# A change to a kernel

A Trainium2 kernel in raw Bass. Each change is traced through the code before it is run; then its result is given, and at the end why.

## The inputs

From the reference program:

~~~python
D_MODEL = 1024
BATCH = 1
SEQ = 512
DEPTH = 2
GRID_W = 64
CTX_LEN = 256
N_EVEN = (DEPTH + 1) // 2
N_ODD = DEPTH // 2
RMS_EPS = 1e-6
POOL_WIDTH = D_MODEL // 2
POOL_WINDOWS = (2, 4, 8, 16)
POOL_GROUP = POOL_WIDTH // len(POOL_WINDOWS)
HG_WIDTH = D_MODEL // 2
HG_HEAD_DIM = 128
HG_HEADS = HG_WIDTH // HG_HEAD_DIM
HG_CHUNK = 64
AB_IN = POOL_WIDTH + 5 * HG_WIDTH
AB_MIX = POOL_WIDTH + HG_WIDTH
ATT_HEAD_DIM = 128
ATT_HEADS = D_MODEL // ATT_HEAD_DIM
ATT_KV_HEADS = 2
ATT_GROUP = ATT_HEADS // ATT_KV_HEADS
ATT_IN = (ATT_HEADS + 2 * ATT_KV_HEADS) * ATT_HEAD_DIM
Q_BLOCK = 128
ROPE_THETA = 10000.0
FFN_HIDDEN = ((8 * D_MODEL + 3 * 256 - 1) // (3 * 256)) * 256
F32 = jnp.float32
N_A_LAYERS = DEPTH // 2
N_B_LAYERS = DEPTH - N_A_LAYERS
GATED_NORM_EPS = 1e-5
SSM_EXPAND = 2
SSM_D_INNER = SSM_EXPAND * D_MODEL
SSM_HEAD_DIM = 64
SSM_N_HEADS = SSM_D_INNER // SSM_HEAD_DIM
SSM_N_GROUPS = 8
SSM_D_STATE = 128
SSM_CONV = 4
SSM_CHUNK = 128
FFN_DIM = 2816
def setup_inputs(seed=0):
    out = dict(first_inputs(seed))
    for name, value in second_inputs(seed + 1).items():
        if name != "x":
            out[name + "_2"] = value
    return out
def setup_inputs(seed=0):
    import zlib
    import numpy as np
    out = dict(_drawn_inputs(seed))
    spreads = {}
    factors = {'norm_g': 2.796,
     'hg_lower': 8.0,
     'hg_onorm_g': 8.0,
     'att_qnorm_g': 8.0,
     'att_knorm_g': 8.0,
     'a_norm_2': 4.427,
     'ssm_conv_b_2': 4.906,
     'ssm_d_2': 200.0,
     'ssm_norm_2': 6.759,
     'kv_norm_2': 8.0,
     'b_norm_2': 8.0,
     'ffn_norm_2': 6.104}
    for name, (base, spread) in spreads.items():
        noise = np.random.default_rng([zlib.crc32(name.encode()), seed]).standard_normal(out[name].shape)
        drawn = base * np.exp(spread * noise) if base else spread * noise
        out[name] = __import__('jax').numpy.asarray(drawn.astype(out[name].dtype))
    for name, factor in factors.items():
        out[name] = (out[name] * factor).astype(out[name].dtype)
    return out
~~~

## The kernel

This version passes the check below. Parts that the changes do not touch are left out, as marked.

~~~python
import numpy as np
import concourse.bass as bass
from concourse import mybir
from contextlib import ExitStack
P = 128
D = 1024
ND = D // P
TL, TC = 512, 256
TA = TL + TC
HID = 2816
NH = HID // P
EPS = 1e-6
GEPS = 1e-5
RAW, SPL = 4, 2
KC = 11
NBANK = 4
# ... lines 17 to 21 left out
NG = 8
NSH = 32
SCALE = float(P) ** -0.5
# ... lines 25 to 27 left out
for _name, _w in (("ada_b", 96), ("norm_g", 64), ("pool_scale", 4), ("hg_lower", 16), ("onorm", 1), ("qn", 1), ("kn", 1),
                  ("a_norm", 8), ("conv_w", 128), ("conv_b", 32), ("ssm_norm", 16), ("d_skip", 16), ("kv_norm", 8),
                  ("b_norm", 8), ("ffn_norm", 16), ("ffn_conv", 264), ("final_norm", 8), ("dt_bias", 1), ("a_log", 1), ("c", 16)):
    VEC[_name] = (_n, _w)
    _n += _w
# ... lines 33 to 39 stand in the diff
NCST = _n
STOP = None
LN_EXP = "natural_log_exp_and_others"
def upto(taken, n, seed=0):
    return taken[0], taken[1] + n + seed
class Counts:
    def __init__(self, make):
        self.make, self.sems, self.at = make, {}, {}
# ... lines 48 to 53 left out
def build(nc, xT, ctxT, cvec, vecs, cst, ada0n, ada0, ada1, w_ab_in, w_ab_out, w_pool, w_f0u, w_f0d, w_att_in, w_att_out,
# ... lines 55 to 58 left out
    with ctx:
# ... lines 60 to 69 left out
        K = 1024
# ... lines 71 to 81 left out
        ones = seq("ones", [P, P])
        ident = seq("ident", [P, P])
# ... lines 84 to 86 left out
        epsv = seq("epsv", [P, 4])
# ... lines 88 to 93 left out
        ps = [two[i // 2][:, 512 * (i % 2):512 * (i % 2) + 512] for i in range(8)]
        def V(name, i=0, n=1):
            a, w = VEC[name]
            return vec[:, a + i:a + i + n]
# ... lines 98 to 100 left out
        def arena(name, shape, off, dt=f32):
            return at(name, shape, A0 + off, dt)
# ... lines 103 to 112 left out
        cnt = Counts(lambda n: ctx.enter_context(nc.semaphore(n)))
# ... lines 114 to 116 left out
        chunk_done = cnt.take("chunk_done", 0)[0]
        mm_free = cnt.take("mm_free", 0)[0]
        const_in = cnt.take("const_in", 0)[0]
        phase_in = cnt.take("phase_in", 0)[0]
# ... lines 121 to 124 left out
        def astep(ins):
            steps["act"] += 1
            ins.then_inc(act_step, 1)
            nc.scalar.wait_ge(act_step, steps["act"])
# ... lines 129 to 133 left out
        def sig(eng, ins, taken, n=1):
            sent[taken] = sent.get(taken, 0) + n
            ins.then_inc(taken[0], n)
            eng.wait_ge(*upto(taken, sent[taken]))
# ... lines 138 to 140 left out
            def __init__(self):
                phases.append(self)
            def sp(self, sp): pass
            def pool(self, pool): pass
            def act(self, act): pass
            def dve(self, dve): pass
            def pe(self, pe): pass
        def loaded(n_dmas):
            progress["phase_in"] += n_dmas
            return 16 * progress["phase_in"]
# ... lines 151 to 153 left out
        class Side:
            def sp(self, sp, i, j): pass
            def act_first(self, act): pass
            def dve_first(self, dve): pass
            def act(self, act, i, q): pass
            def dve(self, dve, i, q): pass
            def pe(self, pe, i, n): pass
        class Gemm(Phase):
# ... lines 162 to 187 left out
            def sp(self, sp):
                def turn(i, a):
# ... lines 190 to 197 left out
            def pool(self, pool):
                def turn(i, a):
# ... lines 200 to 215 left out
            def pe(self, pe):
# ... lines 217 to 220 left out
                def first_pair():
                    pe.wait_ge(split_done, RAW + self.chunk0 + SPL)
                    lat = (self.rhs, lambda n: ps[self.bank(n)][:, 0:self.t])
# ... lines 224 to 236 left out
                def turn(i, a):
# ... lines 238 to 299 left out
            def all_read(self):
# ... lines 301 to 403 left out
            def __init__(self, t=TL, acc=None, bufs=None, bank=6, name="sq", between=()):
                self.n, self.bank, self.between = t, bank, between
                self.acc, self.bufs = wk[0] if acc is None else acc, wk[2:4] if bufs is None else bufs
                self.sq_ready, self.sq_added, self.sq_summed = cnt.take(f"{name}_ready", ND), cnt.take(f"{name}_added", ND - 2), cnt.take(f"{name}_summed", 1)
                self.done = upto(self.sq_summed, 1)
# ... lines 409 to 412 left out
            def act(self, act, t, src):
                if t >= 3:
                    act.wait_ge(*upto(self.sq_added, t - 2))
                nc.scalar.activation(self.buf(t), src, ACT.Square, scale=1.0 / 32).then_inc(self.sq_ready[0], 1)
# ... lines 417 to 430 left out
            def __init__(self):
                self.sum = SquareSum()
                self.rstd_ready = cnt.take("rstd_ready", 1)
                self.done = upto(self.rstd_ready, 1)
# ... lines 435 to 438 left out
            def act(self, g, act, t):
                if t == 0:
                    nc.scalar.preload_act_table_set(LN_EXP)
                act.wait_ge(*g.tile_read(t))
                self.sum.act(act, t, x[:, t])
            def pe(self, pe, t):
                self.sum.pe(pe, t)
# ... lines 446 to 479 left out
            def pe(self, pe, t):
                if t < ND - 1:
                    self.sum.pe(pe, t)
# ... lines 483 to 501 left out
            def pe(self, pe, t):
                self.sum.pe(pe, t)
# ... lines 504 to 532 left out
            def __init__(self, gain, next_gain):
                super().__init__(gain)
                self.next_gain = next_gain
                self.hi, self.lo = cnt.take("h_hi_ready", ND), cnt.take("h_lo_ready", ND)
# ... lines 537 to 573 left out
            def __init__(self, gain):
                super().__init__(gain)
                self.csum = SquareSum(TC, csq[2], csq, 7, "csq")
                self.c_rstd = cnt.take("c_rstd", 1)
# ... lines 578 to 588 left out
            def pe(self, pe, t):
                self.sum.pe(pe, t)
                self.csum.pe(pe, t)
# ... lines 592 to 596 left out
            def __init__(self, dst, t, r=None):
                self.dst, self.t, self.sum = dst, t, SquareSum(t)
                self.r = (rstd if r is None else r)[:, 0:t]
                self.rstd_ready = cnt.take("rstd_ready", 1)
                self.done = upto(self.rstd_ready, 1)
# ... lines 602 to 609 left out
            def pe(self, pe, t):
                self.sum.pe(pe, t)
# ... lines 612 to 638 left out
            def pe(self, pe):
                for k in range(self.nt):
                    pe.wait_ge(self.sq_ready[0], self.sq_ready[1] + k + 1)
                    nc.tensor.matmul(ps[6][:, 0:self.t], ones[:], self.bufs[k % 2][:, 0:self.t], start=k == 0,
                                     stop=k == self.nt - 1).then_inc(self.sq_summed[0], 1)
        class Apply(Phase):
# ... lines 645 to 653 left out
            def dve(self, dve):
# ... lines 655 to 657 left out
                for k in range(self.nt + 1):
# ... lines 659 to 661 left out
                    if k >= 1:
# ... lines 663 to 665 left out
                        if self.shift:
                            ins = nc.vector.scalar_tensor_tensor(self.lo(q), src, self.shift(q), hi, ALU.add, ALU.subtract)
# ... lines 668 to 670 left out
            def act(self, act):
                for k in range(self.nt):
                    act.wait_ge(self.scaled[0], self.scaled[1] + k + 1)
                    bias = self.shift(k) if self.shift else 0.0
                    sig(nc.scalar, nc.scalar.activation(self.hi(k), wk[k % 2][:, 0:self.t], ACT.Identity, bias=bias), self.hi_ready)
        class Residual(Phase):
            def __init__(self, xt, yt, nt, t, gain, rms, gate=None):
                super().__init__()
                self.x, self.y, self.nt, self.t, self.gain, self.rms, self.gate = xt, yt, nt, t, gain, rms, gate
                self.scaled, self.added = cnt.take("y_scaled", nt), cnt.take("x_added", nt)
# ... lines 681 to 699 left out
            def __init__(self, name, off):
                self.raw = [arena(f"{name}_raw{i}", [P, D], off + 4 * K * i) for i in range(2)]
                self.c = arena(f"{name}_c", [P, 2, D], off + 8 * K)
                self.junk = [arena(f"{name}_junk{i}", [P, D], off + (16 + 4 * i) * K) for i in range(2)]
        class AdaC(Phase):
            def __init__(self, bufs, gate):
                super().__init__()
                self.bufs, self.gate = bufs, gate
                self.c_in, self.c_ready = cnt.take("c_in", 32), cnt.take("c_ready", 1)
            def sp(self, sp):
                if self.gate:
                    sp.wait_ge(*self.gate)
                for v in range(2):
                    sp.dma_start(self.bufs.c[:, v], cvec[v:v + 1, :].to_broadcast([P, D])).then_inc(self.c_in[0], 16)
            def act(self, act):
                act.wait_ge(*upto(self.c_in, 32))
                sig(nc.scalar, nc.scalar.activation(self.bufs.c[:, :], self.bufs.c[:, :], ACT.Silu), self.c_ready)
# ... lines 717 to 719 left out
            def __init__(self, w, layer, bufs):
                self.w, self.layer, self.bufs, self.m0, self.col = w, layer, bufs, 32 * layer, 16 - 16 * layer
# ... lines 722 to 731 left out
            def __init__(self, rows, first, per, until):
                self.rows, self.first, self.per, self.until = rows, first, per, until
            def sp(self, sp, i, a, j):
                pair = RAW * i + j - 3
                if 0 <= pair < RAW * self.until:
                    for q in range(2):
                        self.rows.load(sp, self.first + 2 * pair + q, q)
# ... lines 739 to 888 left out
            def pe(self, pe, i, n):
                if (i, n) == (7, 1):
                    pe.wait_ge(*upto(self.folded, ND))
                    nc.tensor.matmul(ps[6][:], ones[:], self.acc, start=True, stop=True).then_inc(self.sum[0], 1)
# ... lines 893 to 1027 left out
        LAT, CTX = slice(TC, TA), slice(0, TC)
# ... lines 1029 to 1050 left out
            def __init__(self):
                super().__init__()
                self.val = loaded(2)
                self.diff, self.lb = cnt.take("lb_diff", 1), cnt.take("lb_ready", 1)
# ... lines 1055 to 1063 left out
            def act(self, act):
                act.wait_ge(self.diff[0], self.diff[1] + 1)
                sig(nc.scalar, nc.scalar.activation(lbv, small[:, 24:32], ACT.Sigmoid), self.lb)
        class Windows:
            def __init__(self, edges):
                self.edges = edges
                self.ready = cnt.take("pool_y", 4)
# ... lines 1071 to 1105 left out
        class Hgrn(Phase):
# ... lines 1107 to 1136 left out
            def chunks(self, *use):
                return self.slot(*use)[:, 0:TA].rearrange("p (c t) -> p c t", c=NCH)
# ... lines 1139 to 1154 left out
            def order(self, d):
                return [1, 0, 5, 4, 3, 2] if d else list(range(NCH))
            def sp(self, sp):
                sp.wait_ge(*upto(self.windows.ready, 4))
                sp.dma_start(p_w[:, :, :], w_pool).then_inc(phase_in, 16)
# ... lines 1160 to 1258 left out
            def act(self, act):
# ... lines 1260 to 1277 left out
                for h in range(HEADS + 1):
# ... lines 1279 to 1299 left out
                    if t >= 0:
                        act.wait_ge(*self.ready("sum", t))
                        sig(nc.scalar, nc.scalar.activation(sq, self.slot("sum", t)[:, 0:TA], ACT.Ln, scale=1.0 / P, bias=epsv[:, 0:1]), self.sum_read)
                        nc.scalar.activation(sq, sq, ACT.Exp, scale=-0.5).then_inc(self.rstd[0], 1)
# ... lines 1304 to 1309 left out
            def dve(self, dve):
# ... lines 1311 to 1335 left out
                def mask(h, l):
# ... lines 1337 to 1339 left out
                    nc.vector.copy_predicated(hg_a[h % 2][:, :, :], m, self.chunks("level", h, l)).then_inc(self.masked[0], 1)
                dve.wait_ge(*self.gate)
                queries(0)
                dve.wait_ge(phase_in, self.windows.edges)
# ... lines 1344 to 1393 left out
        def y_evac(dst, cdst=None):
            def act(g, act, i, a):
                for n in range(g.per):
# ... lines 1397 to 1402 left out
                    ins.then_inc(mm_free, 1)
            return act
        class Swiglu:
            def __init__(self, t, hi_buf, lo_buf):
                self.t, self.hi_buf, self.lo_buf = t, hi_buf, lo_buf
                self.silu, self.gated, self.hi = cnt.take("silu_ready", NH), cnt.take("swiglu_gated", NH), cnt.take("hid_hi_ready", NH)
# ... lines 1409 to 1421 left out
            def dve(self, g, dve, i, a):
                for q in range(2):
                    val = g.out(2 * q + 1)
                    dve.wait_ge(chunk_done, g.tile(i, 2 * q + 1))
                    dve.wait_ge(self.silu[0], self.silu[1] + 2 * i + q + 1)
                    nc.vector.tensor_tensor(val, wk[q][:, 0:self.t], val, ALU.mult).then_inc(self.gated[0], 1)
                    dve.wait_ge(self.hi[0], self.hi[1] + 2 * i + q + 1)
# ... lines 1429 to 1502 stand in the diff
                self.gate, self.val = gate, loaded(2)
            def sp(self, sp):
                sp.wait_ge(*self.gate)
                for name, dst in (("cos2", r2_cos), ("sin2", r2_sin)):
                    a, w = CST[name]
                    sp.dma_start(dst[:], cst[0:32, a:a + w]).then_inc(phase_in, 16)
        class RopeEvac:
# ... lines 1510 to 1513 left out
                self.swapped, self.turned, self.roped = cnt.take("rope_swapped", tiles), cnt.take("rope_parts", 2 * tiles), cnt.take("roped", tiles)
            def act(self, g, act, i, a):
                for n in range(4):
                    g.side.act(act, i, n)
                    if 4 * a + n < self.tiles:
                        act.wait_ge(self.roped[0], self.roped[1] + 4 * i + n + 1)
# ... lines 1520 to 1524 left out
                    nc.scalar.copy(dst, src).then_inc(mm_free, 1)
            def dve(self, g, dve, i, a):
                if a == 0:
                    dve.wait_ge(phase_in, self.val)
                    dve.wait_ge(*self.tail.done)
                for n in range(4):
# ... lines 1531 to 1534 left out
                    if 4 * a + n < self.tiles:
                        v, w, t = g.out(n)[0:32], ps[6 + n % 2][0:32, :], wk[2 + n % 2][0:32, :]
                        dve.wait_ge(self.scaled[0], self.scaled[1] + m + 1)
                        nc.vector.stream_shuffle(w, v, SWAP).then_inc(self.swapped[0], 1)
                        dve.wait_ge(self.swapped[0], self.swapped[1] + m + 1)
# ... lines 1540 to 1542 left out
                        nc.vector.tensor_tensor(v, v, t, ALU.add).then_inc(self.roped[0], 1)
        class NextGain(Side):
            def __init__(self, gain):
                self.gain, self.free = gain, cnt.take("h_free", ND - 1)
                self.scaled, self.hi, self.lo = cnt.take("x_scaled", ND), cnt.take("h_hi_ready", ND), cnt.take("h_lo_ready", ND)
# ... lines 1548 to 1560 left out
            def dve(self, dve, i, n):
                if (i, n) != (2, 3):
                    return
                for k in range(ND):
# ... lines 1565 to 1577 stand in the diff
                        pe.wait_ge(*upto(self.copied, i - 1))
                    for j, (src, _) in enumerate(g):
                        last = nc.tensor.transpose(ps[6 + i % 2][:, j * P:(j + 1) * P], src, ident[:])
                    last.then_inc(self.turned[0], 1)
            def act(self, act):
                for i, g in enumerate(self.groups):
                    act.wait_ge(*upto(self.turned, i + 1))
                    for j, (_, dst) in enumerate(g):
                        ins = nc.scalar.copy(dst, ps[6 + i % 2][:, j * P:(j + 1) * P])
                    sig(nc.scalar, ins, self.copied)
# ... lines 1588 to 1596 stand in the diff
                self.pt, self.pt_copied = cnt.take("pt_in_ps", 2 * n), cnt.take("pt_copied", 2 * n)
                self.pv, self.hi, self.lo = cnt.take("pv_in_ps", h), cnt.take("att_hi", h), cnt.take("att_lo", h)
                self.done = upto(self.lo, h)
# ... lines 1600 to 1602 left out
            def pe(self, pe):
# ... lines 1604 to 1610 left out
                def turned(u):
                    pe.wait_ge(*upto(self.p_normed, u + 1))
                    for g in range(2):
                        if u >= 1:
                            pe.wait_ge(*upto(self.pt_copied, 2 * u + g - 1))
                        for c in range(4 * g, 4 if g == 0 else 6):
                            last = nc.tensor.transpose(ps[4 + g][:, c % 4 * P:(c % 4 + 1) * P], s_buf[u % 4][:, c * P:(c + 1) * P], ident[:])
# ... lines 1618 to 1623 stand in the diff
                    for c in ((0, 1), (2,), (3, 4), (5,))[quarter]:
# ... lines 1625 to 1636 stand in the diff
                for u in range(self.n + 7):
                    if 0 <= u - 1 < self.n:
                        m = u - 1
# ... lines 1640 to 1647 left out
                    if u >= 10 and (u - 10) % 4 == 0:
                        h = (u - 10) // 4
                        dve.wait_ge(*upto(self.hi, h + 1))
                        nc.vector.tensor_tensor(self.heads[h]["lo"], ps[6 + h % 2][:], self.heads[h]["hi"].bitcast(f32), ALU.subtract).then_inc(self.lo[0], 1)
            def act(self, act):
                for u in range(self.n + 6):
# ... lines 1654 to 1669 left out
                    if u >= 9 and (u - 9) % 4 == 0:
                        h = (u - 9) // 4
                        act.wait_ge(*upto(self.pv, h + 1))
                        nc.scalar.copy(self.heads[h]["hi"], ps[6 + h % 2][:]).then_inc(self.hi[0], 1)
# ... lines 1674 to 1687 left out
        class Dilated(Phase):
# ... lines 1689 to 1705 left out
            def sp(self, sp):
                sp.wait_ge(*self.early)
                for name, dst in (("band", d_band), ("dilated", d_mask)):
                    a, w = CST[name]
                    sp.dma_start(dst[:], cst[:, a:a + w]).then_inc(phase_in, 16)
# ... lines 1711 to 1809 left out
            def act(self, act):
# ... lines 1811 to 1815 left out
                for u in range(16 + 5):
# ... lines 1817 to 1830 left out
                    if u < 16:
# ... lines 1832 to 1835 left out
                        for n in range(4):
                            ins = nc.scalar.activation(d_p[u % 4][:, 256 * n:256 * n + 256], two[u % 2][:, 256 * n:256 * n + 256], ACT.Exp,
                                                       bias=self.col(u, "neg")[:, n:n + 1], scale=SCALE, accum_out=self.col(u, "sum")[:, n:n + 1])
# ... lines 1839 to 1852 left out
        class SsmConv:
            def __init__(self, tail):
                self.tail, self.scaled = tail, cnt.take("scaled", 48)
                self.first, self.tap, self.out = cnt.take("conv_first", 32), cnt.take("conv_tap", 2 * 32), cnt.take("conv_out", 32)
# ... lines 1857 to 1869 left out
            def dve(self, g, dve, i, a):
                if a == 0:
                    dve.wait_ge(*self.tail.done)
                for n in range(4):
# ... lines 1874 to 1881 left out
                    for e, j in enumerate((2, 1, 0)):
# ... lines 1883 to 1885 left out
                        ins = nc.vector.scalar_tensor_tensor(acc[:, back:TL], g.out(n)[:, 0:TL - back], w, acc[:, back:TL], ALU.mult, ALU.add)
# ... lines 1887 to 1911 left out
        class DtSide(Side):
# ... lines 1913 to 1942 left out
            def act(self, act, i, n):
# ... lines 1944 to 1946 left out
                bias = vec[0:NSH, a:a + 1]
# ... lines 1948 to 1974 left out
            def dve(self, dve, i, n):
# ... lines 1976 to 1978 left out
                bias = vec[0:NSH, a:a + 1]
# ... lines 1980 to 2021 left out
        class Ssd(Phase):
# ... lines 2023 to 2043 left out
            def pe(self, pe):
# ... lines 2045 to 2052 left out
                def head(g):
                    _, b, cc = tiles(g)
# ... lines 2055 to 2107 left out
                for g in range(NG):
                    _, b, cc = tiles(g)
# ... lines 2110 to 2192 left out
            def dve(self, dve):
# ... lines 2194 to 2215 left out
                def tokens(g):
# ... lines 2217 to 2229 left out
                for g in range(NG):
# ... lines 2231 to 2249 left out
                    for k in range(4):
                        for t in range(2):
                            x_, e = zx[:, 16 + 2 * g + t], s_e[t][:]
                            if k:
                                dve.wait_ge(*upto(self.y_step, 8 * g + 2 * (k - 1) + t + 1))
                            if k == 0:
                                dve.wait_ge(*upto(self.e_ready, 2 * g + t + 1))
                                dve.wait_ge(*upto(self.yo, 2 * g + t + 1))
                                ins = nc.vector.tensor_tensor(e, e, ps[6 + t][:], ALU.mult)
                            elif k == 1:
                                dve.wait_ge(*upto(self.yd, 4 * g + 2 * t + 2))
                                ins = nc.vector.tensor_tensor(e, e, ps[4 + t][:], ALU.add)
                            elif k == 2:
                                ins = nc.vector.scalar_tensor_tensor(e, x_, vec[:, a + 2 * g + t:a + 2 * g + t + 1], e, ALU.mult, ALU.add)
                            else:
                                ins = nc.vector.tensor_tensor(x_, e, zx[:, 2 * g + t], ALU.mult)
# ... lines 2266 to 2268 left out
        class ConvFfn:
            def __init__(self, layer, tail):
                self.layer, self.tail, self.scaled = layer, tail, cnt.take("scaled", 2 * NH)
                self.first, self.tap = cnt.take("conv_first", 2 * NH), cnt.take("conv_tap", 4 * NH)
                self.silu, self.gated, self.hi = cnt.take("silu_ready", NH), cnt.take("swiglu_gated", NH), cnt.take("hid_hi_ready", NH)
# ... lines 2274 to 2289 left out
            def dve(self, g, dve, i, a):
                if a == 0:
                    dve.wait_ge(*self.tail.done)
                for q in range(2):
                    m = 2 * i + q
                    for e in range(2):
# ... lines 2296 to 2299 left out
                        for j in (1, 0):
# ... lines 2301 to 2303 left out
                            nc.vector.scalar_tensor_tensor(wk[n][:, back:TL], g.out(n)[:, 0:TL - back], self.col(i, n, j), wk[n][:, back:TL],
                                                           ALU.mult, ALU.add).then_inc(self.tap[0], 1)
# ... lines 2306 to 2310 left out
                    nc.vector.tensor_tensor(self.hid(hid_lo, i, q), gate, self.hid(hid_hi, i, q).bitcast(f32), ALU.subtract).then_inc(mm_free, 2)
        class Load(Phase):
            def __init__(self):
                super().__init__()
            def sp(self, sp):
                sp.dma_start(vec[:], vecs).then_inc(const_in, 16)
                a, w = CST["ident"]
                sp.dma_start(ident[:], cst[:, a:a + w]).then_inc(const_in, 16)
            def dve(self, dve):
# ... lines 2320 to 2322 left out
                for sem_, n in SEEDS:
                    if n and sem_ is not mm_free and sem_ is not chunk_done and sem_ is not split_done:
                        dve.sem_inc(sem_, n)
                dve.wait_ge(const_in, 32)
            def act(self, act):
                act.sem_inc(mm_free, NBANK)
                act.wait_ge(const_in, 32)
                act.wait_ge(dve_step, 1)
            def pool(self, pool):
                pool.sem_inc(split_done, RAW)
            def pe(self, pe):
                pe.sem_inc(chunk_done, SPL)
                pe.wait_ge(dve_step, 1)
                pe.wait_ge(const_in, 32)
        class Store(Phase):
            def __init__(self, rms):
                super().__init__()
                self.rms, self.scaled = rms, cnt.take("out_scaled", ND)
# ... lines 2341 to 2357 left out
        gain = lambda v, q, l=0: lambda k: gains[l][:, v, q, k:k + 1]
# ... lines 2359 to 2371 left out
        gm = Gemm(w_ab_in, 24, 1, 8, hrhs, ctx_rhs=crhs, evac_act=z_evac_act, peel=(1, 2, 3, 4, 5), gate_k=ap.tile_ready, gate_c=apc.tile_ready, rows=turns0,
# ... lines 2373 to 2376 left out
        gm = OutGemm(w_ab_out, 1, 8, lambda k: (mix_hi[k][:, LAT], mix_lo[k][:, LAT]), tail, ctx_rhs=lambda k: (mix_hi[k][:, CTX], mix_lo[k][:, CTX]),
                     k_gate=lambda k: upto(hg.pool_lo, 4) if k < 4 else upto(hg.mix_lo, k - 3), banks=(0, 1, 2), ctx_banks=(3, 4, 5))
        def product(tail, g):
# ... lines 2380 to 2391 left out
        gm = OutGemm(w_f0d, 2, KC, lambda k: (hid_hi[:, k], hid_lo[:, k]), tail, gate=rows1.done,
# ... lines 2393 to 2395 left out
        lat = LatChainSide(gain(0, 3), tail, gain(0, 0, 1), shift(0, 0, 1))
# ... lines 2397 to 2399 left out
        gm = OutGemm(w_f0d, 2, KC, lambda k: (hidc_hi[:, k], hidc_lo[:, k]), tail, gate=guc.all_read, t=TC, hi_act=True)
        z1 = arena("z1", [P, 12, TA], 48 * K)
        v1 = arena("v1", [P, 12, P], 84 * K)
        o1_hi = [arena(f"o1_hi{h}", [P, TL], (48 + 3 * h) * K, f32r) for h in range(8)]
        o1_lo = [arena(f"o1_lo{h}", [P, TL], (90 + 2 * h) * K, f32r) for h in range(8)]
        def z1_evac(g, act, i, a):
            for n in range(4):
                act.wait_ge(chunk_done, g.tile(i, n))
                dst = z1[:, bass.ds(4 * i + n, 1)].rearrange("p o t -> p (o t)")
                ins = nc.scalar.copy(dst[:, 0:TL], g.out(n))
                if a == 2:
                    ins = nc.scalar.copy(dst[:, TL:TA], g.ctx_out(n))
# ... lines 2412 to 2425 stand in the diff
        r = NormAddGainTail(gain(0, 3, 1), vgain("a_norm"))
        gm = ffn_add(w_f1u, w_f1d, ap, Swiglu(TL, hid_hi, hid_lo), r)
        sc = SsmConv(r)
        dt = DtSide(at_.done)
        gm = Gemm(w_ssm, 48, 1, 8, hrhs, evac_act=sc.act, evac_dve=sc.dve, peel=(1, 2, 3, 4), gate_k=r.tile_ready, table=ACT.Silu, side=dt, early=r)
        s = Ssd(gm, sc.out, dt)
        r = AddGainTail(vgain("ffn_norm"))
        gm = product(r, OutGemm(w_ssm_out, 2, 8, lambda k: (ssm_hi[k][:], ssm_lo[k][:]), r, gate=s.y_tile(NG - 1, 1), bank_gate=upto(s.rs, NG),
# ... lines 2434 to 2441 left out
        gm = Gemm(w_kv, 12, 1, 8, hrhs, evac_act=re.act, evac_dve=re.dve, peel=(1, 2), early=r, side=ng, free_k=ng.free[0])
        ng.last_read = (chunk_done, gm.tile(2, 3))
        re = RopeEvac(q2, 24, tuple(range(8, 24)), rt.val, 24, r)
        gm = Gemm(w_q, 24, 1, 8, hrhs, evac_act=re.act, evac_dve=re.dve, peel=(1, 2, 3, 4, 5), early=ng)
        tk = Tokens([(kv[:, 6 + v, c * P:(c + 1) * P], v2[:, v * 4 + c]) for v in range(6) for c in range(4)], gm.all_read)
        at_ = Dilated(tk.done, ng.last_read)
        r = AddGainTail(vgain("ffn_norm", 8))
        gm = product(r, OutGemm(w_o, 1, 8, lambda k: (o2_hi[k][:], o2_lo[k][:]), r, k_gate=lambda k: upto(at_.lo, k + 1), banks=(4, 5, 7, 3)))
# ... lines 2450 to 2454 left out
        def _(sp):
# ... lines 2456 to 2458 left out
        def _(pool):
# ... lines 2460 to 2462 left out
        def _(act):
# ... lines 2464 to 2466 left out
        def _(dve):
            for ph in phases[:STOP]:
                ph.dve(dve)
        @block.tensor
# ... lines 2471 to 2476 stand in the diff
        a, w = CST[name]
        c[:v.shape[0], a:a + w] = v.reshape(v.shape[0], w)
    put("ident", np.eye(P))
    t = np.arange(TL)
# ... lines 2481 to 2499 stand in the diff
    band = np.concatenate([np.where(k_ >= q_, 0, NEG), np.where(k_ <= q_, 0, NEG)], 1)
    put("band", np.stack([np.where(np.arange(2 * P) < P, NEG, band)] + [band] * 3, 1))
    put("dilated", np.concatenate([np.where(k_ <= q_, 0, NEG), np.where(((q_ - k_) % 4 == 0) & (k_ <= q_), 0, NEG)], 1))
    put("ssd_mask", np.where(s_ <= t_, 0, NEG))
    pe = np.zeros((4, 4, 8))
    for g in range(4):
        w = 2 << g
        for a, n in ((0, TC), (1, TL)):
            tt = np.arange(n)
# ... lines 2509 to 2512 left out
def kernel(**inp):
    import concourse.bacc as bacc
    from concourse.bass_utils import run_bass_kernel_spmd as run
    inp = {k: np.asarray(v) for k, v in inp.items()}
    def chunks(w, kt, order=None):
# ... lines 2518 to 2522 left out
    def cols(v):
        return np.ascontiguousarray(v.reshape(-1, P).T)
    def pairs(n):
        return np.arange(2 * n).reshape(2, n).T.reshape(-1)
    vecs = np.zeros((P, NVEC), np.float32)
    def put(name, v):
        a, w = VEC[name]
        vecs[:v.shape[0], a:a + w] = v
    put("ada_b", cols(inp["ada_b"]))
    put("norm_g", cols(inp["norm_g"]))
# ... lines 2533 to 2540 stand in the diff
    put("ssm_norm", cols(inp["ssm_norm_2"]))
    put("d_skip", cols(np.repeat(inp["ssm_d_2"].reshape(-1), 64)))
    put("kv_norm", cols(inp["kv_norm_2"]))
    put("b_norm", cols(inp["b_norm_2"]))
# ... lines 2545 to 2547 left out
    put("final_norm", cols(inp["final_norm_2"]))
    put("dt_bias", inp["ssm_dt_bias_2"].reshape(NSH, 1))
    put("a_log", inp["ssm_a_log_2"].reshape(NSH, 1))
# ... lines 2551 to 2556 stand in the diff
        "ada0n": np.ascontiguousarray(inp["ada_w"][0][:, :2 * D].reshape(ND, P, 2 * D)),
        "ada0": np.ascontiguousarray(inp["ada_w"][0][:, 2 * D:].T.reshape(32, P, D)), "ada1": np.ascontiguousarray(inp["ada_w"][1].T.reshape(48, P, D)),
# ... lines 2559 to 2565 stand in the diff
        "w_o": chunks(inp["att_w_o_2"][0], 8),
        "w_f2u": chunks(inp["ffn_w_up_2"][0], 8, pairs(NH)), "w_f2d": chunks(inp["ffn_w_down_2"][0], KC),
        "w_f3u": chunks(inp["ffn_w_up_2"][1], 8, pairs(NH)), "w_f3d": chunks(inp["ffn_w_down_2"][1], KC),
    }
# ... lines 2570 to 2575 left out
~~~

## The check

Each version is built for the chip and then run in the instruction-level simulator with its race detector on. The run must end, and the outputs must be finite and agree with the reference within bounds. A version can fail by a data race, a semaphore race, a deadlock, NaN or inf, wrong values, a read of memory that it has not written, or a refusal by the build. The simulator fills memory that was never written with NaN and refuses most reads of bytes that still belong to an earlier tile.

## Change 1, to the kernel above

~~~diff
--- before.py
+++ after.py
@@ -33,7 +33,7 @@
 NVEC = _n
 CST = {}
 _n = 0
-for _name, _w in (("ident", 128), ("rot1", 128), ("cos1", TL), ("sin1", TL), ("cos2", TL), ("sin2", TL),
+for _name, _w in (("ident", 128), ("cos1", TL), ("sin1", TL), ("cos2", TL), ("sin2", TL),
                   ("hg_mask", 5 * 128), ("band", 1024), ("dilated", 256), ("pool_edge", 4 * 32), ("ssd_mask", 128)):
     CST[_name] = (_n, _w)
     _n += _w
@@ -1429,74 +1429,78 @@
                     nc.vector.tensor_tensor(self.hid(self.lo_buf, i, q), val, self.hid(self.hi_buf, i, q).bitcast(f32),
                                             ALU.subtract).then_inc(mm_free, 2)
                     g.side.dve(dve, i, q)
-        r_cos = arena("r_cos", [P, TL], 121 * K)
-        r_sin = arena("r_sin", [P, TL], 123 * K)
-        r_rot = arena("r_rot", [P, P], 125 * K)
-        r_sq = [arena(f"r_sq{i}", [P, TA], (32 + 3 * i) * K) for i in range(2)]
-        r_rs = [arena(f"r_rs{i}", [P, TA], (38 + 3 * i) * K) for i in range(2)]
-        r_t = [arena(f"r_t{i}", [P, TL], (44 + 2 * i) * K) for i in range(2)]
+        r_cos = arena("r_cos", [P, TL], 114 * K)
+        r_sin = arena("r_sin", [P, TL], 116 * K)
+        r_swap = [arena("r_swap0", [P, TL], 96 * K), arena("r_swap1", [P, TL], 118 * K)]
+        r_sq = [arena(f"r_sq{i}", [P, TA], (84 + 3 * i) * K) for i in range(2)]
+        r_rs = [arena(f"r_rs{i}", [P, TA if i >= 8 else TL], (90 + 2 * i if i < 3 else 10 + 2 * i if i < 9 else 29) * K) for i in range(10)]
+        SWAP = [(i + 16) % 32 for i in range(32)]
+        class HeadSide(Side):
+            def __init__(self, heads, chain, tables_free):
+                self.heads, self.chain, self.val, self.tables_free = heads, chain, loaded(2), tables_free
+                n = len(heads)
+                self.head_sq, self.head_sum, self.head_rstd = cnt.take("head_sq", n), cnt.take("head_sum", n), cnt.take("head_rstd", n)
+                self.last_q = max(m for m, (_, t, _) in enumerate(heads) if t == TL)
+            def sums(self, m):
+                return (ps[7][:], None) if self.heads[m][1] == TL else (ps[4 + m % 2][:], ps[m % 2][:, 0:TC])
+            def sp(self, sp, i, j):
+                if isinstance(i, int) and (i, j) == (1, 0):
+                    sp.wait_ge(*self.tables_free)
+                    for name, dst in (("cos1", r_cos), ("sin1", r_sin)):
+                        a, w = CST[name]
+                        sp.dma_start(dst[:], cst[:, a:a + w]).then_inc(phase_in, 16)
+            def dve_first(self, dve):
+                self.chain.dve_first(dve)
+            def act(self, act, i, n):
+                self.chain.act(act, i, n)
+                t = 4 * i + n
+                if t < len(self.heads):
+                    x_, w, _ = self.heads[t]
+                    if t >= 2:
+                        act.wait_ge(*upto(self.head_sum, t - 1))
+                    nc.scalar.activation(r_sq[t % 2][:, 0:w], x_, ACT.Square).then_inc(self.head_sq[0], 1)
+                m = t - 1
+                if 0 <= m < len(self.heads):
+                    w, r = self.heads[m][1], r_rs[m]
+                    lat, ctx_ = self.sums(m)
+                    act.wait_ge(*upto(self.head_sum, m + 1))
+                    if ctx_ is not None:
+                        astep(nc.scalar.activation(r[:, TL:w], ctx_, ACT.Ln, scale=1.0 / P, bias=epsv[:, 0:1]))
+                    astep(nc.scalar.activation(r[:, 0:TL], lat, ACT.Ln, scale=1.0 / P, bias=epsv[:, 0:1]))
+                    nc.scalar.activation(r[:, 0:w], r[:, 0:w], ACT.Exp, scale=-0.5).then_inc(self.head_rstd[0], 1)
+            def pe(self, pe, i, n):
+                self.chain.pe(pe, i, n)
+                m = 4 * i + n - 1
+                if 0 <= m < len(self.heads):
+                    w = self.heads[m][1]
+                    lat, ctx_ = self.sums(m)
+                    pe.wait_ge(*upto(self.head_sq, m + 1))
+                    if 1 <= m <= self.last_q:
+                        pe.wait_ge(*upto(self.head_rstd, m))
+                    if ctx_ is not None:
+                        nc.tensor.matmul(ctx_, ones[:], r_sq[m % 2][:, TL:w], start=True, stop=True)
+                    nc.tensor.matmul(lat, ones[:], r_sq[m % 2][:, 0:TL], start=True, stop=True).then_inc(self.head_sum[0], 1)
+                if m == self.last_q + 2:
+                    pe.wait_ge(*upto(self.head_rstd, self.last_q + 1))
         class Rope(Phase):
-            def __init__(self, tiles, which, gate, temps):
+            def __init__(self, side):
                 super().__init__()
-                self.tiles, self.which, self.gate, self.val, self.temps = tiles, which, gate, loaded(3), temps
-                n = len(tiles)
-                self.head_sq, self.head_sum, self.head_rstd = cnt.take("head_sq", n), cnt.take("head_sum", n), cnt.take("head_rstd", n)
-                self.head_normed, self.rotated, self.rope_cos = cnt.take("head_normed", n), cnt.take("rotated", n), cnt.take("rope_cos", n)
-                self.rope_sin, self.roped = cnt.take("rope_sin", n), cnt.take("roped", n)
+                self.side, n = side, len(side.heads)
+                self.head_normed, self.swapped = cnt.take("head_normed", n), cnt.take("rope_swapped", n)
+                self.rope_cos, self.rope_sin, self.roped = cnt.take("rope_cos", n), cnt.take("rope_sin", n), cnt.take("roped", n)
                 self.done = upto(self.roped, n)
-            def sp(self, sp):
-                sp.wait_ge(*self.gate)
-                for name, dst in (("cos", r_cos), ("sin", r_sin), ("rot", r_rot)):
-                    a, w = CST[f"{name}{self.which}"]
-                    sp.dma_start(dst[:], cst[:, a:a + w]).then_inc(phase_in, 16)
-            def act(self, act):
-                act.wait_ge(*self.gate)
-                for j, (x_, t, gain) in enumerate(self.tiles):
-                    if gain is not None:
-                        sig(nc.scalar, nc.scalar.activation(r_sq[j % 2][:, 0:t], x_, ACT.Square), self.head_sq)
-                        act.wait_ge(*upto(self.head_sum, j + 1))
-                        if j >= 2:
-                            act.wait_ge(*upto(self.head_normed, j - 1))
-                        r = r_rs[j % 2]
-                        if t > TL:
-                            astep(nc.scalar.activation(r[:, TL:t], ps[2 * (j % 2) + 1][:, 0:t - TL], ACT.Ln, scale=1.0 / P, bias=epsv[:, 0:1]))
-                        astep(nc.scalar.activation(r[:, 0:TL], ps[2 * (j % 2)][:, 0:TL], ACT.Ln, scale=1.0 / P, bias=epsv[:, 0:1]))
-                        sig(nc.scalar, nc.scalar.activation(r[:, 0:t], r[:, 0:t], ACT.Exp, scale=-0.5), self.head_rstd)
-            def pe(self, pe):
-                pe.wait_ge(*self.gate)
-                pe.wait_ge(phase_in, self.val)
-                for j in range(len(self.tiles) + 1):
-                    if j < len(self.tiles) and self.tiles[j][2] is not None:
-                        t = self.tiles[j][1]
-                        pe.wait_ge(*upto(self.head_sq, j + 1))
-                        if t > TL:
-                            nc.tensor.matmul(ps[2 * (j % 2) + 1][:, 0:t - TL], ones[:], r_sq[j % 2][:, TL:t], start=True, stop=True)
-                        nc.tensor.matmul(ps[2 * (j % 2)][:, 0:TL], ones[:], r_sq[j % 2][:, 0:TL], start=True, stop=True).then_inc(self.head_sum[0], 1)
-                    if j >= 1:
-                        m = j - 1
-                        if self.tiles[m][2] is not None:
-                            pe.wait_ge(*upto(self.head_normed, m + 1))
-                        if m >= 2:
-                            pe.wait_ge(*upto(self.rope_sin, m - 1))
-                        nc.tensor.matmul(ps[4 + m % 2][:, 0:TL], r_rot[:], self.tiles[m][0][:, 0:TL], start=True, stop=True).then_inc(self.rotated[0], 1)
             def dve(self, dve):
-                dve.wait_ge(*self.gate)
-                dve.wait_ge(phase_in, self.val)
-                for j in range(len(self.tiles) + 1):
-                    if j < len(self.tiles) and self.tiles[j][2] is not None:
-                        x_, t, gain = self.tiles[j]
-                        dve.wait_ge(*upto(self.head_rstd, j + 1))
-                        sig(nc.vector, nc.vector.scalar_tensor_tensor(x_, x_, gain, r_rs[j % 2][:, 0:t], ALU.mult, ALU.mult), self.head_normed)
-                    if j >= 1:
-                        m = j - 1
-                        x_, tt = self.tiles[m][0], self.temps[m % 2]
-                        dve.wait_ge(*upto(self.rotated, m + 1))
-                        sig(nc.vector, nc.vector.tensor_tensor(tt[:], r_sin[:], ps[4 + m % 2][:, 0:TL], ALU.mult), self.rope_sin)
-                        sig(nc.vector, nc.vector.tensor_tensor(x_[:, 0:TL], x_[:, 0:TL], r_cos[:], ALU.mult), self.rope_cos)
-                        sig(nc.vector, nc.vector.tensor_tensor(x_[:, 0:TL], x_[:, 0:TL], tt[:], ALU.add), self.roped)
+                dve.wait_ge(phase_in, self.side.val)
+                for j, (x_, t, gain) in enumerate(self.side.heads):
+                    w, q = r_swap[j % 2][:], x_[:, 0:TL]
+                    dve.wait_ge(*upto(self.side.head_rstd, j + 1))
+                    sig(nc.vector, nc.vector.scalar_tensor_tensor(x_, x_, gain, r_rs[j][:, 0:t], ALU.mult, ALU.mult), self.head_normed)
+                    sig(nc.vector, nc.vector.stream_shuffle(w, q, SWAP), self.swapped)
+                    sig(nc.vector, nc.vector.tensor_tensor(w, w, r_sin[:], ALU.mult), self.rope_sin)
+                    sig(nc.vector, nc.vector.tensor_tensor(q, q, r_cos[:], ALU.mult), self.rope_cos)
+                    sig(nc.vector, nc.vector.tensor_tensor(q, q, w, ALU.add), self.roped)
         r2_cos = arena("r2_cos", [32, TL], 128 * K)
         r2_sin = arena("r2_sin", [32, TL], 130 * K)
-        SWAP = [(i + 16) % 32 for i in range(32)]
         class RopeTables(Phase):
             def __init__(self, gate):
                 super().__init__()
@@ -1565,13 +1569,17 @@
                     dve.wait_ge(*upto(self.hi, k + 1))
                     nc.vector.tensor_tensor(h_lo[:, k], ps[4 + k % 2][:], h_hi[:, k].bitcast(f32), ALU.subtract).then_inc(self.lo[0], 1)
         class Tokens(Phase):
-            def __init__(self, pairs, gate):
+            def __init__(self, pairs, gate, inside=False):
                 super().__init__()
+                self.inside = inside
                 self.groups = [pairs[i:i + 4] for i in range(0, len(pairs), 4)]
                 self.gate = gate
                 self.turned, self.copied = cnt.take("turned", len(self.groups)), cnt.take("turned_copied", len(self.groups))
                 self.done = upto(self.copied, len(self.groups))
             def pe(self, pe):
+                if not self.inside:
+                    self.turn(pe)
+            def turn(self, pe):
                 pe.wait_ge(*self.gate)
                 for i, g in enumerate(self.groups):
                     if i >= 2:
@@ -1588,9 +1596,10 @@
         s_buf = [arena(f"s_buf{i}", [P, 6 * P], 3 * K * i) for i in range(4)]
         pt_buf = [arena(f"pt_buf{i}", [P, 6, TL], (20 + 12 * i) * K) for i in range(2)]
         class Attention(Phase):
-            def __init__(self, heads, gate):
+            def __init__(self, heads, rope, tokens):
                 super().__init__()
-                self.heads, self.gate, self.n = heads, gate, 4 * len(heads)
+                self.rope, self.tokens = rope, tokens
+                self.heads, self.n = heads, 4 * len(heads)
                 n, h = self.n, len(heads)
                 self.qk, self.row_max, self.neg_max = cnt.take("qk_in_ps", n), cnt.take("row_max", n), cnt.take("neg_max", n)
                 self.p_exp, self.p_inv, self.p_normed = cnt.take("p_exp", n), cnt.take("p_inv", n), cnt.take("p_normed", n)
@@ -1618,6 +1627,8 @@
                         last.then_inc(self.pt[0], 1)
                 def values(h, quarter):
                     if quarter == 0:
+                        if h == 0:
+                            pe.wait_ge(*self.tokens.done)
                         if h >= 2:
                             pe.wait_ge(*upto(self.lo, h - 1))
                         pe.wait_ge(*upto(self.pt_copied, 8 * h + 8))
@@ -1625,12 +1636,16 @@
                         last = nc.tensor.matmul(ps[6 + h % 2][:], self.heads[h]["values"][c], pt_buf[h % 2][:, c], start=c == 0, stop=c == 5)
                     if quarter == 3:
                         last.then_inc(self.pv[0], 1)
-                pe.wait_ge(*self.gate)
+                nq = len(self.heads)
                 for u in range(self.n + 6):
+                    if u % 16 == 0 and u < self.n:
+                        pe.wait_ge(*upto(self.rope.roped, nq + u // 16 + 1))
                     if 0 <= u - 2 < self.n:
                         turned(u - 2)
                     if u < self.n:
                         scores(u)
+                    if u == 0:
+                        self.tokens.turn(pe)
                     if u >= 6:
                         values((u - 6) // 4, (u - 6) % 4)
             def dve(self, dve):
@@ -2412,14 +2427,15 @@
                 ins.then_inc(mm_free, 1)
                 g.side.act(act, i, n)
         cc = CtxChainSide(gain(1, 3), tail, gain(1, 0, 1), shift(1, 0, 1))
+        hs = HeadSide([(z1[:, j, 0:TL], TL, V("qn")) for j in range(8)] + [(z1[:, 8 + j], TA, V("kn")) for j in range(2)], cc, lat.done)
         gm = Gemm(w_att_in, 12, 1, 8, lambda k: (h_hi[:, k], h_lat_lo[:, k]), ctx_rhs=crhs, ctx_from=8, evac_act=z1_evac, peel=(1, 2), gate=lat.done,
-                  side=cc, gate_ctx=cc.done)
-        rp = Rope([(z1[:, j, 0:TL], TL, V("qn")) for j in range(8)] + [(z1[:, 8 + j], TA, V("kn")) for j in range(2)], 1, gm.all_read, r_t)
-        tk = Tokens([(z1[:, 10 + v, c * P:(c + 1) * P], v1[:, v * 6 + c]) for v in range(2) for c in range(6)], rp.done)
+                  side=hs, gate_ctx=cc.done)
+        rp = Rope(hs)
+        tk = Tokens([(z1[:, 10 + v, c * P:(c + 1) * P], v1[:, v * 6 + c]) for v in range(2) for c in range(6)], gm.all_read, inside=True)
         at_ = at1 = Attention([dict(q=[z1[:, h, n * P:(n + 1) * P] for n in range(4)],
                               keys=[(z1[:, 8 + h // 4, 0:TL], 0, TL), (z1[:, 8 + h // 4, TL:TA], TL, TC)],
                               values=[v1[:, (h // 4) * 6 + c] for c in range(6)],
-                              hi=o1_hi[h][:], lo=o1_lo[h][:]) for h in range(8)], tk.done)
+                              hi=o1_hi[h][:], lo=o1_lo[h][:]) for h in range(8)], rp, tk)
         r = NormAddTail(gain(0, 1, 1))
         gm = OutGemm(w_att_out, 1, 8, lambda k: (o1_hi[k][:], o1_lo[k][:]), r, k_gate=lambda k: upto(at1.lo, k + 1))
         ap = Apply(xt, ND, TL, gain(0, 2, 1), shift(0, 1, 1), hhi, hlo, r)
@@ -2471,6 +2487,9 @@
         def _(pe):
             for ph in phases[:STOP]:
                 ph.pe(pe)
+def head_dims():
+    r = np.arange(32)
+    return np.concatenate([64 * (q // 2) + 16 * (q % 2) + r % 16 + 32 * (r // 16) for q in range(4)])
 def tables():
     c = np.zeros((P, NCST), np.float32)
     def put(name, v):
@@ -2481,19 +2500,14 @@
     inv = 10000.0 ** (-np.arange(32, dtype=np.float32) / np.float32(32))
     pos = [(t // 64).astype(np.float32), (t % 64).astype(np.float32)]
     ang = [p[None, :] * inv.astype(np.float32)[:, None] for p in pos]
-    put("cos1", np.concatenate([np.cos(ang[0])] * 2 + [np.cos(ang[1])] * 2))
-    put("sin1", np.concatenate([np.sin(ang[0])] * 2 + [np.sin(ang[1])] * 2))
+    sign = np.concatenate([-np.ones((32, 1)), np.ones((32, 1))] * 2)
+    order = head_dims()
+    put("cos1", np.concatenate([np.cos(ang[0])] * 2 + [np.cos(ang[1])] * 2)[order])
+    put("sin1", (sign * np.concatenate([np.sin(ang[0])] * 2 + [np.sin(ang[1])] * 2))[order])
     inv2 = np.power(np.float32(500000.0), -np.arange(0, 32, 2, dtype=np.float32) / np.float32(32))
     a2 = t.astype(np.float32)[None, :] * inv2[:, None]
     put("cos2", np.concatenate([np.cos(a2), np.cos(a2), np.ones((96, TL))]))
     put("sin2", np.concatenate([-np.sin(a2), np.sin(a2), np.zeros((96, TL))]))
-    for name, halves in (("rot1", [(0, 32), (64, 32)]),):
-        r = np.zeros((P, P))
-        for a, h in halves:
-            for i in range(h):
-                r[a + h + i, a + i] = -1.0
-                r[a + i, a + h + i] = 1.0
-        put(name, r)
     s_, t_ = np.arange(P)[:, None], np.arange(P)[None, :]
     put("hg_mask", np.stack([(s_ // (2 * half) == t_ // (2 * half)) & (s_ // half != t_ // half) for half in LEVELS[:5]], 1).astype(np.float32))
     q_, k_ = np.arange(P)[:, None], np.arange(P)[None, :]
@@ -2533,8 +2547,8 @@
     put("pool_scale", cols(inp["pool_scale"]))
     put("hg_lower", cols(inp["hg_lower"]))
     put("onorm", cols(inp["hg_onorm_g"]))
-    put("qn", cols(inp["att_qnorm_g"]))
-    put("kn", cols(inp["att_knorm_g"]))
+    put("qn", cols(inp["att_qnorm_g"])[head_dims()])
+    put("kn", cols(inp["att_knorm_g"])[head_dims()])
     put("a_norm", cols(inp["a_norm_2"]))
     put("conv_w", cols(inp["ssm_conv_w_2"]))
     put("conv_b", cols(inp["ssm_conv_b_2"]))
@@ -2551,6 +2565,8 @@
     put("c", np.stack([inp["c"].reshape(ND, P).T, inp["c_ctx"].reshape(ND, P).T], 2).reshape(P, 2 * ND))
     head_order = [0, 1, 2, 3, 20, 21, 22, 23] + [4 + 4 * part + h for h in range(4) for part in range(4)]
     ssm = inp["ssm_w_in_2"][0]
+    heads = np.arange(10)[:, None] * P + head_dims()[None, :]
+    att_in = inp["att_w_in"][0][:, np.concatenate([heads.reshape(-1), np.arange(10 * P, 12 * P)])]
     arrays = {
         "xT": np.ascontiguousarray(inp["x"][0].T), "ctxT": np.ascontiguousarray(inp["ctx"][0].T),
         "cvec": np.stack([inp["c"].reshape(-1), inp["c_ctx"].reshape(-1)]), "vecs": vecs, "cst": tables(),
@@ -2559,7 +2575,7 @@
         "w_ab_in": chunks(inp["ab_w_in"][0], 8, head_order), "w_ab_out": chunks(inp["ab_w_out"][0], 8),
         "w_pool": np.ascontiguousarray(inp["pool_w"][0].transpose(1, 0, 2)),
         "w_f0u": chunks(inp["ffn_w_in"][0], 8, pairs(NH)), "w_f0d": chunks(inp["ffn_w_out"][0], KC),
-        "w_att_in": chunks(inp["att_w_in"][0], 8), "w_att_out": chunks(inp["att_w_out"][0], 8),
+        "w_att_in": chunks(att_in, 8), "w_att_out": chunks(inp["att_w_out"][0], 8),
         "w_f1u": chunks(inp["ffn_w_in"][1], 8, pairs(NH)), "w_f1d": chunks(inp["ffn_w_out"][1], KC),
         "w_ssm": chunks(ssm[:, :6144], 8), "w_dt": np.ascontiguousarray(ssm[:, 6144:].reshape(ND, P, NSH).transpose(1, 0, 2)),
         "w_ssm_out": chunks(inp["ssm_w_out_2"][0], 8), "w_kv": chunks(inp["w_kv_2"], 8), "w_q": chunks(inp["att_w_q_2"][0], 8),
~~~

### Trace

1. Hunks in order.
- `CST` drops `rot1`.
- `r_cos`, `r_sin`, `r_swap`, `r_sq` and ten `r_rs` get arena places. `HeadSide` makes head statistics inside the w_att_in Gemm, with `head_sq`, `head_sum`, `head_rstd` and banks 7, 4/5 and 0/1. `Rope` becomes DVE only, with `stream_shuffle`.
- `Tokens` gains `inside` and `turn`.
- `Attention` drops `pe.wait_ge(*self.gate)` and waits on `rope.roped`. It calls `tokens.turn(pe)` after `scores(0)` and waits on `tokens.done` before the first values.
- The phase list attaches `hs` in place of `cc`.
- `head_dims` permutes tables, gains and weight columns.

2. Does the shuffle equal the old rotation? For q=0, `head_dims` gives old dims 0..15 then 32..47; q=1 gives 16..31 then 48..63; q=2 and q=3 add 64. `SWAP` exchanges i and i+16 inside each 32 partitions, so old dim d meets d+32. The old matrix gave −x[d+32] in rows 0..31 and +x[d] in rows 32..63, and `sign` holds −1 and +1 there before `[order]`. Q and k columns and both gains use the same order, so scores keep their sum. Values (tiles 10, 11) are not permuted. The values agree.

3. Arena places. `r_rs` 0..2 lie at 90, 92, 94 K. Indices 3..7 lie at 16..24 K, 2 K each. Index 8 is TA wide at 26..29 K, and index 9 is at 29..32 K. `r_swap0` is 96..98 K, `r_cos` 114..116, `r_sin` 116..118, `r_swap1` 118..120. None overlap. `r_sq` at 84..90 K overlays `v1` (12*512 B = 6 K), which ACT writes only in `Tokens.act`, after ACT has waited `head_sum` 10. `pt_buf0` at 20..32 K overlays `r_rs`; its copies need `p_normed`, which needs Attention's work on the DVE queue behind `Rope.dve`. These close. Whether the ctx chain uses 16..32 K or 114..120 K is in lines left out.

4. Do the counts run without a cycle? ACT slot 0 squares head 0 (`head_sq` 1). PE slot 1 has m=0, waits `head_sq` 1 and sums into ps[7] (`head_sum` 1). ACT slot 1 squares head 1, waits `head_sum` 1 and makes rstd 0. Middle, PE slot 6: m=5 waits `head_sq` 6 and `head_rstd` 5, which ACT slot 5 gives. Last, PE slot 10: m=9 waits `head_sq` 10; ACT slot 10 waits `head_sum` 10. Also at m=9 the PE waits `head_rstd` 8, before tile 11. Each wait looks back to an earlier slot or one the other engine can reach. How `Gemm.pe` calls the side is left out.

5. Is the input of the Square complete? The evacuation runs `ins = nc.scalar.copy(dst[:, 0:TL], g.out(n))`, then `ins.then_inc(mm_free, 1)`, then `g.side.act(act, i, n)`. There, after `self.chain.act`, come `x_, w, _ = self.heads[t]` and `nc.scalar.activation(r_sq[t % 2][:, 0:w], x_, ACT.Square)`. With t=0, `x_` is z1[:, 0, 0:TL], the bytes the preceding copy writes. At t=0 and t=1 `HeadSide.act` itself has no wait before the Square. At t=5 it waits `head_sum` 4, which concerns head 3. At t=8 it waits `head_sum` 7, about head 6, while both the latent and the context copies of tile 8 are read. None of these waits depends on the current copy.

6. Could another line close step 5? `mm_free` is incremented by the copy, but no printed ACT line between the copy and the Square waits on it. The code elsewhere puts `astep` or `sig` between dependent ACT instructions: the two Ln steps in this same method carry `astep` before the Exp reads `r`. The Trainium skill's VectorE page states that a same-engine read after write needs a semaphore, and it reports a ScalarE accumulator output read stale by the next op as `scale`. A queue that is FIFO in issue does not supply completion. `self.chain.act` is left out; it could contain an `astep` at some slots, but it was written for the ctx chain, which must end before the context products of turn 2 (`gate_ctx=cc.done`). At slots 8 and 9 nothing printed can supply the wait. The access pair copy → Square on z1 is unordered.

7. The removed gate. Formerly `tk.done` held all of Attention's PE work. Now at u=0 the PE waits `rope.roped` 9 and issues `scores(0)`. Head 9's context sum went to `ps[m % 2][:, 0:TC]` = ps[1], and ACT reads it with Ln in slot 10 before `head_rstd` 10. `roped` 9 depends on `head_rstd` 9, which is head 8. DVE reaches `head_rstd` 10 only for j=9, after `roped` 9. `gm.all_read` is waited in `tokens.turn`, after `scores(0)`. If `scores(0)` writes ps[0] and ps[1], as banks 4..7 being taken by `turned` and `values` suggests, that write has no printed ordering with the ACT read of ps[1]. The body of `scores` is left out, so this one is only probable.

8. Values and keys afterwards. `u=16` waits `roped` 10, covering key head 9. `u=0` covers all queries and key head 8 in its latent part, and its context columns through `head_normed`, waited before the shuffle. `tokens.turn` waits `all_read` before reading z1 10 and 11, and `tokens.done` precedes the first use of `v1`. Those reads are ordered.

9. Table load. `sp` at (1, 0) sends two DMAs, matching `loaded(2)`, and DVE waits `phase_in` at `self.side.val`. Nothing is read early there.

10. Weighing. The rotation, space and counts hold. The certain gap is ACT reading its own fresh z1 copy with no completion wait, met in the first turns of the Gemm on every schedule; the ps[1] overlap comes later and is less certain. Both are unordered accesses to memory, so the race detector is expected to stop the run. The doubt is whether hidden chain lines, or the detector's treatment of same-queue ACT work, cover the first.

Verdict before the run: it fails with a data race (chance of passing: 27 in 100).

### Result

The version failed with a data race.

~~~text
RaceCondition: Single-core race (core 0)
READ(z1_300) without proper synchronization with prior op WRITE(z1_300) which is Activation instruction #411, but this READ is only synchronized with Activation instructions through #410.
Prior Instruction I-3988 : ACT TensorCopy wait:S[chunk_done]>=155 out=[dt.float32@z1_300_set:[[9216, 128], [1, 512]]] in=[dt.float32@two0_set:[[1024, 128], [1, 512]]]  update:S[mm_free]++1
Current Instruction I-3989 : ACT Activation out=[dt.float32@r_sq0_174_set:[[768, 128], [1, 512]]] in=[dt.float32@z1_300_set:[[9216, 128], [1, 512]], 0, 1, 0] func=ActivationFunctionType.Square  update:S[head_sq]++1
~~~

## Trying a fix

Steps 5 and 6 found it: I-3988 is the ACT copy into z1 (#411), I-3989 the Square that reads it, synchronized only through #410. The copy must be awaited, then mm_free raised. Step 7's likely ps[1] overlap has the same slip; PE needs head_rstd 10 before scores(0).

~~~diff
--- before.py
+++ after.py
@@ -1638,4 +1638,5 @@
                         last.then_inc(self.pv[0], 1)
                 nq = len(self.heads)
+                pe.wait_ge(*upto(self.rope.side.head_rstd, len(self.rope.side.heads)))
                 for u in range(self.n + 6):
                     if u % 16 == 0 and u < self.n:
@@ -2425,5 +2426,6 @@
                 if a == 2:
                     ins = nc.scalar.copy(dst[:, TL:TA], g.ctx_out(n))
-                ins.then_inc(mm_free, 1)
+                astep(ins)
+                act.sem_inc(mm_free, 1)
                 g.side.act(act, i, n)
         cc = CtxChainSide(gain(1, 3), tail, gain(1, 0, 1), shift(1, 0, 1))
~~~

The copy signals act_step, ACT waits for it, then adds the same one count to mm_free, so neither the Square nor a PSUM reuse can precede completion. At turn 2 the awaited last copy follows the latent one. The head_rstd wait cannot cycle, since its sums belong to the earlier Gemm. The risks are how a standalone sem_inc is judged, and overlaps in left-out chain or Gemm lines hidden by this first stop. A pass is moderately likely. Chance of passing: 68 in 100.

The patched version passed the check.

The run confirms that the patched version meets no fault in the check; it was not run on a chip. The patch cures the copy-to-Square fault. It also makes ACT wait for tiles 10 and 11, which no Square reads. The try calls step 7's overlap the same slip, but it is a different one: a possible PE write against an ACT read on another engine, after the gate on Attention's PE work was removed. The added `head_rstd` wait rests on a guess at the left-out body of `scores`, and no run tested that hunk alone.

## Why change 1 failed

The deciding rule is the message's: on ScalarE a wait or an explicit drain must cover the writer even on the same engine. Before the change, `Rope.act` first waited `self.gate`, which was `gm.all_read`, and only then squared the heads.

The Trainium skill's VectorE page says a same-engine read after write is unsafe without a semaphore. It measured stale tails on VectorE and a stale operand on ScalarE. Harm on a chip is plausible for this pair of a ScalarE copy and a full-tile read, but neither version was run on a chip.

The trace in hindsight. The trace's verdict was right. Steps 5 and 6 decided it, and they hold. The result settles the doubt in steps 6 and 10 about `self.chain.act`: at slot 0 it supplies no wait that covers the copy. It also settles that the checker does not excuse same-queue ACT work.

Step 7 rested on the left-out body of `scores`. Its ps[1] overlap did not appear in the message, and the patched version orders it before any run could show it alone, so it stays unproven. Step 3 left the chain's places open, and step 4 the call of the side in `Gemm.pe`.

To carry over. When work moves from a later phase into a side hook called right after an evacuation copy, check that a wait that covers that copy's completion stands before the hook reads its output, even on the same engine. The increment may be the copy's own or that of a later compute instruction on its engine, as the patch does for the latent copy at turn 2.
